# A change to a kernel

A Trainium2 kernel in raw Bass. Each change is traced through the code before it is run; then its result is given, and at the end why.

## The inputs

From the reference program:

~~~python
D_MODEL = 2048
BATCH = 1
SEQ = 256
DEPTH = 2
N_MIXERS = 2
N_HEADS = 16
HEAD_DIM = D_MODEL // N_HEADS
D_FF = 4 * D_MODEL
CONV_WIDTH = 3
Q_BLOCK = 128
N_ATTN_LAYERS = (DEPTH + 1) // 2
N_CONV_LAYERS = DEPTH // 2
N_MOD = 6
DEEPNORM_ALPHA = (2.0 * DEPTH) ** 0.25
DEEPNORM_BETA = (8.0 * DEPTH) ** -0.25
LN_EPS = 1e-5
MOD_INIT_SCALE = 0.1
kernel_name = "hybrid_stickbreak_shortconv_deepnorm_adaln"
_drawn_inputs = setup_inputs
def setup_inputs(seed: int = 0) -> dict:
    key = jax.random.key(seed)
    ks = jax.random.split(key, 20)
    d, f = D_MODEL, D_FF
    nrm = jax.random.normal
    x = nrm(ks[0], (BATCH, SEQ, d), jnp.float32)
    c = nrm(ks[1], (BATCH, d), jnp.float32)
    mod_w = nrm(ks[2], (DEPTH, d, N_MOD * d), jnp.float32) * (d ** -0.5) * MOD_INIT_SCALE
    mod_b = nrm(ks[3], (DEPTH, N_MOD * d), jnp.float32) * 0.01
    ln_g = 1.0 + 0.02 * nrm(ks[4], (DEPTH, 2, d), jnp.float32)
    ln_b = 0.02 * nrm(ks[5], (DEPTH, 2, d), jnp.float32)
    v_col_scale = jnp.concatenate([jnp.ones((2 * d,), jnp.float32),
                                   jnp.full((d,), DEEPNORM_BETA, jnp.float32)])
    attn_w_qkv = nrm(ks[6], (N_ATTN_LAYERS, d, 3 * d), jnp.float32) * (d ** -0.5) * v_col_scale
    attn_w_o = nrm(ks[7], (N_ATTN_LAYERS, d, d), jnp.float32) * (d ** -0.5) * DEEPNORM_BETA
    conv_w_in = nrm(ks[8], (N_CONV_LAYERS, d, 3 * d), jnp.float32) * (d ** -0.5)
    conv_w = nrm(ks[9], (N_CONV_LAYERS, CONV_WIDTH, d), jnp.float32) * (CONV_WIDTH ** -0.5)
    conv_b = nrm(ks[10], (N_CONV_LAYERS, d), jnp.float32) * 0.01
    conv_w_out = nrm(ks[11], (N_CONV_LAYERS, d, d), jnp.float32) * (d ** -0.5) * DEEPNORM_BETA
    mlp_w1 = nrm(ks[12], (DEPTH, d, f), jnp.float32) * (d ** -0.5) * DEEPNORM_BETA
    mlp_b1 = nrm(ks[13], (DEPTH, f), jnp.float32) * 0.01
    mlp_w2 = nrm(ks[14], (DEPTH, f, d), jnp.float32) * (f ** -0.5) * DEEPNORM_BETA
    mlp_b2 = nrm(ks[15], (DEPTH, d), jnp.float32) * 0.01
    return {"x": x, "c": c, "mod_w": mod_w, "mod_b": mod_b, "ln_g": ln_g, "ln_b": ln_b,
            "attn_w_qkv": attn_w_qkv, "attn_w_o": attn_w_o,
            "conv_w_in": conv_w_in, "conv_w": conv_w, "conv_b": conv_b, "conv_w_out": conv_w_out,
            "mlp_w1": mlp_w1, "mlp_b1": mlp_b1, "mlp_w2": mlp_w2, "mlp_b2": mlp_b2}
def setup_inputs(seed=0):
    import zlib
    import numpy as np
    out = dict(_drawn_inputs(seed))
    spreads = {}
    factors = {'mod_b': 5.646, 'conv_b': 8.0, 'mlp_b1': 8.0, 'mlp_b2': 5.372}
    for name, (base, spread) in spreads.items():
        noise = np.random.default_rng([zlib.crc32(name.encode()), seed]).standard_normal(out[name].shape)
        drawn = base * np.exp(spread * noise) if base else spread * noise
        out[name] = __import__('jax').numpy.asarray(drawn.astype(out[name].dtype))
    for name, factor in factors.items():
        out[name] = (out[name] * factor).astype(out[name].dtype)
    return out
~~~

## The kernel

This version passes the check below. Parts that the changes do not touch are left out, as marked.

~~~python
from contextlib import ExitStack
import numpy as np
import concourse.bass as bass
from concourse import mybir
F32 = mybir.dt.float32
F32R = mybir.dt.float32r
ALU = mybir.AluOpType
ACT = mybir.ActivationFunctionType
P = 128
CREDIT_RAW = 8
CREDIT_SPLIT = 4
CREDIT_BANKS = 2
CREDIT_STAGE = 2
SHIFT_M, SCALE_M, GATE_M, SHIFT_F, SCALE_F, GATE_F = range(6)
UNITS = 6
def build_trunk(nc, x, c, mod_w, mod_b, ln_g, ln_b, attn_w_qkv, attn_w_o,
                conv_w_in, conv_w, conv_b, conv_w_out, mlp_w1, mlp_b1, mlp_w2, mlp_b2, out):
    _, T, D = x.shape
    DEPTH = mod_w.shape[0]
    FF = mlp_w1.shape[2]
    KT = D // P
    TT = T // P
    HEADS = KT
    GC = 512
    GT = GC // P
    NCH = 8
    CK = KT // NCH
    NG = D // GC
    FC = FF // D
    SLOTS = 4
# ... lines 31 to 35 left out
    LNS = 2 * DEPTH
    assert DEPTH == 2 and T == 2 * P and KT == 16 and conv_w.shape[1] == 3
    W_O = 3 * NG
    W_MLP = [W_O + NG, 0]
    W_CIN = W_MLP[0] + 2 * NG * FC
    W_COUT = W_CIN + 3 * NG
    W_MLP[1] = W_COUT + NG
    W_END = W_MLP[1] + 2 * NG * FC
    W_TAIL = [W_O, W_CIN - NG, W_COUT, W_END - NG]
    N_CHUNKS = W_END * NCH
    S_CONV = NG * FC
    S_MLP = [0, S_CONV + 2 * NG]
    U_MLP = [0, NG * FC + 3 * NG]
    U_CIN = NG * FC
    UNIT_GROUPS = ([W_MLP[0] + f * 2 * NG + g for f in range(FC) for g in range(NG)]
                   + [W_CIN + i for i in range(3 * NG)]
                   + [W_MLP[1] + f * 2 * NG + g for f in range(FC) for g in range(NG)])
    QUADS = P // 32
    SWAP_DMAS = 16 * QUADS
    QUARTERS = KT // GT
# ... lines 56 to 61 stand in the diff
    CHUNKS = [(v, jj) for v, (_, _, jjs) in enumerate(VISITS) for jj in jjs]
    LAST_CHUNK = {v: n for n, (v, _) in enumerate(CHUNKS)}
    N_VISITS = len(VISITS)
    QC = QKV * PART_CH
    BANK0 = N_VISITS - W_O
    def goes_on(v):
        return LEADING <= v < 2 * LEADING or QKV + LEADING <= v < N_VISITS
    MODT = UNITS * KT
    RING = 5
    WIDE = 2 * GC
    WT = WIDE // P
    HALVES = D // WIDE
# ... lines 74 to 78 left out
    PAIRS = KT // 2
    START_TILES = 2 * PAIRS
    PART_OPS = 2 * PAIRS + 1
    def start_tiles(b):
        return slice(b * GT // 2, (b + 1) * GT // 2) if b < 2 else slice((b - 1) * GT, b * GT)
    def unit_of(b):
        return UNIT_ORDER[(b - STARTS) // HALVES], (b - STARTS) % HALVES
    def block_of(unit, half=HALVES - 1):
        return STARTS + HALVES * UNIT_ORDER.index(unit) + half
# ... lines 88 to 129 left out
    TURN_BEHIND = {5: (0,), 6: (1,), 7: (2, 3)}
# ... lines 131 to 141 left out
    def light_step(n):
        while True:
# ... lines 144 to 146 left out
            elif W_CIN <= w < W_COUT:
# ... lines 148 to 156 left out
    for n0, n1, b1 in ((N_MLP0 + 2 * NCH + 4, W_TAIL[1] * NCH + 12, block_of(UNITS + SCALE_F)),
# ... lines 158 to 163 left out
        for n in range(n0, n1):
# ... lines 165 to 167 left out
            if TILES_OF[n] and done % KT == 0:
                b = done // KT
                turn = light_step(n)
                part = light_step(turn + 1)
                TURN_AT[turn], PART_AT[part], FOLD_AT[part + 1 + NCH], MOD_AT[part + 8] = b, b, b, b
                if is_gate(b):
                    LINE_AT[part + 9 + NCH], ROW_AT[part + 11 + NCH] = b, b
# ... lines 175 to 182 left out
    V_LNB = V_LNG + LNS * KT
    V_CW = V_LNB + LNS * KT
# ... lines 185 to 188 left out
    with ctx:
        def sb(name, shape, dt=F32):
            return ctx.enter_context(nc.sbuf_tensor(name, shape, dt))
        def sem(name):
            return ctx.enter_context(nc.semaphore(name))
        with ExitStack() as early:
            q_t = early.enter_context(nc.sbuf_tensor("q_t", [P, KT, T], F32))
            k_t = early.enter_context(nc.sbuf_tensor("k_t", [P, KT, T], F32))
            v_tok = early.enter_context(nc.sbuf_tensor("v_tok", [P, TT, D], F32))
            early.enter_context(nc.sbuf_tensor("under_res", [P, TT, D], F32))
        with ExitStack() as early:
            early.enter_context(nc.sbuf_tensor("under_hid", [P, 2, KT, T], F32R))
            spare_high = early.enter_context(nc.sbuf_tensor("spare_high", [P, SPARES, CK, GC], F32R))
            spare_low = early.enter_context(nc.sbuf_tensor("spare_low", [P, SPARES, CK, GC], F32R))
# ... lines 203 to 205 left out
        res = sb("res", [P, TT, D])
        h_high = sb("h_high", [P, KT, T], F32R)
        h_low = sb("h_low", [P, KT, T], F32R)
        raw = sb("raw", [P, NCH, CK, GC])
        w_high = sb("w_high", [P, SLOTS, CK, GC], F32R)
        w_low = sb("w_low", [P, SLOTS, CK, GC], F32R)
        mod_raw = sb("mod_raw", [P, RING, WIDE])
        mod_acc = sb("mod_acc", [P, 2, WIDE])
        gate_row = sb("gate_row", [P, D])
# ... lines 215 to 232 left out
        coef = sb("coef", [P, LNS - 1, 3, KT])
# ... lines 234 to 238 left out
        stats = sb("stats", [P, TT, NG, 6])
# ... lines 240 to 244 left out
        moments = sb("moments", [P, TT, 2])
# ... lines 246 to 249 left out
        bank = [ctx.enter_context(nc.psum_tensor(f"bank{i}", [P, 512], F32)) for i in range(8)]
        mod_ps = bank[4]
        z_ps = [bank[(5, 6, 7, 0)[s % 4]] for s in range(HEADS - 1)] + [bank[4]]
        o_ps = [bank[2][:, 0:T], bank[3][:, 0:T]]
        x_ps = [bank[5], bank[6], bank[7], bank[4]]
        gate_ps = [bank[4], bank[7]]
        def turned_sums(b):
            return bank[4], bank[1 if b == HEADS_BLOCK else 7]
        c_ps = bank[5][:, 0:KT]
        def start_ps(v):
            return bank[2 * (v % 2)], bank[2 * (v % 2) + 1]
        def x_in_ps(k):
            return bank[5 + k % GT // 2][:, T * (k % 2):T * (k % 2 + 1)]
        def h0_pieces(b):
            if b == 0:
                return [(slice(k, k + 1), stage[:, 0, k:k + 1]) for k in range(GT // 2)]
# ... lines 266 to 271 left out
        c_turned = sem("c_turned")
        small_in = sem("small_in")
        x_in = sem("x_in")
        gate_in = sem("gate_in")
        rows_in = sem("rows_in")
        y_in = sem("y_in")
        consts = sem("consts")
        raw_in = [sem(f"raw_in{j}") for j in range(NCH)]
        mod_in = [sem(f"mod_in{r}") for r in range(RING)]
        raw_used = sem("raw_used")
        high_done = sem("high_done")
        chunk_mult = sem("chunk_mult")
        banks_free = sem("banks_free")
# ... lines 285 to 290 stand in the diff
        pads = sem("pads")
        hidden_high = sem("hidden_high")
        squared = sem("squared")
        mod_chain = sem("mod_chain")
        gate_upper = sem("gate_upper")
        gate_split = sem("gate_split")
        mod_sums = sem("mod_sums")
        mod_reduced = sem("mod_reduced")
        mod_done = sem("mod_done")
        gate_done = sem("gate_done")
        biases_in = sem("biases_in")
        mod_turned = sem("mod_turned")
# ... lines 303 to 307 left out
        gate_rows = sem("gate_rows")
# ... lines 309 to 324 left out
        ln_stat = sem("ln_stat")
        ln_chain = sem("ln_chain")
# ... lines 327 to 354 left out
        END = W_END - NG + NG - 1
        LAST = [w + NG - 1 for w in W_TAIL[:LNS - 1]]
        FIRST = [w + NG for w in W_TAIL[:LNS - 1]]
# ... lines 358 to 364 left out
        def free_after(n):
            w, j = divmod(n, NCH)
            if w == END:
# ... lines 368 to 373 left out
        def chunk_slots(n):
            if n // NCH == END and n % NCH < SLOTS:
                halves = [t[:, :, :].rearrange("p k t -> p (k t)").rearrange("p (s c n) -> p s c n", s=SLOTS, c=CK)
                          for t in (h_high, h_low)]
                return halves[0][:, n % SLOTS], halves[1][:, n % SLOTS]
            slot = slot_of(n)
            if slot >= SLOTS:
                return spare_high[:, slot - SLOTS], spare_low[:, slot - SLOTS]
            return w_high[:, slot], w_low[:, slot]
# ... lines 383 to 386 left out
        scaled = flat(gated[:, :, :])[:, 0:TT * GC].rearrange("p (t n) -> p t n", t=TT)
# ... lines 388 to 392 left out
        def turned_h(q):
            return sig_rows[:, q * GC:(q + 1) * GC].rearrange("p (m t) -> p m t", m=GT)
        def cols(g):
            return slice(g * GC, (g + 1) * GC)
        def toks(t):
            return slice(t * P, (t + 1) * P)
        block = ctx.enter_context(nc.Block())
        @block.sync
        def _(sp_):
            mod_units = mod_rows[0].rearrange("p k (u n) -> p k u n", n=D)
            def weights(w):
                if w < W_MLP[0]:
                    return wo_rows, 0, (w - W_O) * GC
                if W_CIN <= w < W_COUT:
                    n, g = divmod(w - W_CIN, NG)
                    return cin_rows, 0, (1, 2, 0)[n] * D + g * GC
                if W_COUT <= w < W_MLP[1]:
                    return cout_rows, 0, (w - W_COUT) * GC
                layer = int(w >= W_MLP[1])
                f, g = divmod(w - W_MLP[layer], 2 * NG)
                if g < NG:
                    return w1_rows[layer], 0, f * D + g * GC
                return w2_rows[layer], f * KT, (g - NG) * GC
            def load_chunk(n):
                if n < N_O:
                    v, jj = CHUNKS[n]
                    r, g, _ = VISITS[v]
                    k = r * GT + CK * jj
                    src = qkv_rows[:, k:k + CK, g * GC:(g + 1) * GC]
                else:
                    rows, k0, col = weights(n // NCH)
                    k = k0 + CK * (n % NCH)
                    src = rows[:, k:k + CK, col:col + GC]
                sp_.wait_ge(raw_used, n + 1)
                sp_.dma_start(raw[:, n % NCH, :, :], src).then_inc(raw_in[n % NCH], 16)
            def load_tiles(i0, i1):
                for i in range(i0, i1):
# ... lines 430 to 432 left out
                    if b == 0:
                        part, pair = divmod(i, PAIRS)
# ... lines 435 to 438 left out
                    elif b < QUARTERS:
                        sp_.dma_start(mod_raw[:, i % RING, :].rearrange("p (a n) -> p a n", a=2),
                                      mod_units[:, k, 0:2, b * GC:(b + 1) * GC]).then_inc(mod_in[i % RING], 16)
                    else:
                        unit, half = unit_of(b + 1)
# ... lines 444 to 448 left out
            sp_.dma_start(res[:, :, 0:GC], x_rows[:, :, 0:GC]).then_inc(x_in, 16)
# ... lines 450 to 454 left out
            for n in range(FIRST_STEP, N_HEADS + AHEAD):
                load_chunk(n)
                if n == X_LOAD:
                    sp_.dma_start(res[:, :, GC:D], x_rows[:, :, GC:D]).then_inc(x_in, 16)
# ... lines 459 to 486 left out
            def load_row(b):
                i = gates_turned(b) - 1
                sp_.wait_ge(line_out, 16 * (i + 1))
                sp_.wait_ge(banks_free, BANK0 + CREDIT_BANKS + W_TAIL[i // HALVES] + NG)
# ... lines 491 to 510 left out
            for t in range(TT):
                for q in range(NG) if t < TT - 1 else (2, 1, 0, 3):
# ... lines 513 to 518 left out
                    sp_.dma_start(o_rows[:, t, cols(q)], res[:, t, cols(q)]).then_inc(out_dma, 16)
            sp_.wait_ge(out_dma, 16 * NG * TT)
        @block.gpsimd
        def _(pool):
# ... lines 523 to 540 left out
            def coefficients(n):
                half = n % 2
# ... lines 543 to 559 left out
            for q in BY_POOL:
                rows = res[:, TT - 1, cols(q)]
                pool.wait_ge(rows_in, 32 * LNS)
                pool.wait_ge(out_scaled, 1)
                pool.tensor_tensor(rows, rows, b_last[:, cols(q)], ALU.add).then_inc(out_pool, 1)
        COEF_DONE = [4 * (n + 1) for n in range(LNS - 1)]
        @block.scalar
        def _(act):
# ... lines 568 to 576 left out
            for b, parts in enumerate(batches):
                row = 0 if b else KT
                for part in parts:
                    n = part.shape[0]
                    act.dma_start(vrow[row:row + n, b, :], part).then_inc(small_in, 16)
# ... lines 582 to 586 left out
            act.activation(vec[:, 0:V_CW], bank[7][:, 0:V_CW], ACT.Copy).then_inc(turned_out, 1)
            act.activation(vec[:, V_CW:V_ALL], bank[6][:, 0:V_ALL - V_CW], ACT.Copy).then_inc(turned_out, 1)
            def load_gate_biases():
                for i, unit in enumerate(GATES):
                    col = unit % UNITS * D
                    src = mod_b[unit // UNITS, col:col + D]
# ... lines 593 to 595 left out
                    else:
                        act.dma_start(gate_row[:, :], src.partition_broadcast(P)).then_inc(gate_in, 16)
# ... lines 598 to 605 left out
            def high(n):
# ... lines 607 to 613 left out
                act.wait_ge(chunk_mult, free_after(n) + 1 + CREDIT_SPLIT)
                act.activation(chunk_slots(n)[0], raw[:, n % NCH], ACT.Copy).then_inc(high_done, 1)
            def highs(w, late=None, first=SLOTS, late_at=SLOTS + 2):
# ... lines 617 to 622 left out
                act.wait_ge(chunk_mult, w * NCH + (CREDIT_SPLIT + NCH))
# ... lines 624 to 633 left out
            def visit_banks(v):
                r, g, _ = VISITS[v]
                if g >= QK:
                    rows = v_tok[:, :, cols(g - QK)]
                    return [(start_ps(v)[t][:, :], rows[:, t, :]) for t in range(TT)]
                rows = flat((q_t, k_t)[g // NG][:, g % NG * GT:(g % NG + 1) * GT, :])
                return [(start_ps(v)[b][:, :], rows[:, b * 2 * T:(b + 1) * 2 * T]) for b in range(2)]
            def take_out(v):
                act.wait_ge(chunk_mult, LAST_CHUNK[v] + 1 + CREDIT_SPLIT)
# ... lines 643 to 652 left out
            def make_h0(b):
                act.wait_ge(cond_dve, b + 4)
                act.wait_ge(turned, 5 + max(b, 1))
                for ks, rows in h0_pieces(b):
# ... lines 657 to 660 left out
                    act.activation(h_high[:, ks, :], rows, ACT.Copy).then_inc(h0_high, 1)
# ... lines 662 to 715 left out
            def root(n, t):
                i = n * TT + t
                var, r = roots[:, t, 0:1], roots[:, t, 1:2]
                act.wait_ge(ln_chain, 5 * i + 2)
# ... lines 720 to 797 left out
            act.wait_ge(ln_chain, 5 * (n * TT + t) + 5)
# ... lines 799 to 803 left out
            for q in BY_PE:
                act.wait_ge(out_mult, q + 1)
                act.activation(res[:, t, cols(q)], bank[4 + q][:, :], ACT.Copy).then_inc(out_copied, 1)
        @block.vector
        def _(dve):
            dve.nop().then_inc(raw_used, CREDIT_RAW)
            dve.nop().then_inc(post_done, CREDIT_STAGE)
            dve.wait_ge(cond_act, 1)
            dve.tensor_scalar(cond[:, 0, :], cond[:, 0, :], 1.0, None, ALU.add).then_inc(cond_dve, 1)
# ... lines 813 to 815 left out
            dve.tensor_tensor(cond[:, 1, :], cond[:, 0, :], c_ps, ALU.mult).then_inc(cond_dve, 1)
            dve.wait_ge(cond_dve, 3)
            def add_tiles(i0, i1):
                for i in range(i0, i1):
                    b, k = divmod(i, KT)
                    rows = mod_raw[:, i % RING, :]
                    dve.wait_ge(mod_in[i % RING], tile_loaded(i))
                    if b == 0:
                        part, pair = divmod(i, PAIRS)
                        sums = [mod_acc[:, part, 0:GC], mod_acc[:, part, GC:WIDE]]
                        for a in range(2):
                            k = 2 * pair + a
                            if pair == 0:
                                dve.tensor_scalar(sums[a], rows[:, a * GC:(a + 1) * GC], cond[:, 1, k:k + 1], None,
                                                  ALU.mult).then_inc(mod_chain, 1)
                            else:
                                dve.wait_ge(mod_chain, chained(i - 1) - 1 + a)
                                dve.scalar_tensor_tensor(out=sums[a], in0=rows[:, a * GC:(a + 1) * GC],
                                                         scalar=cond[:, 1, k:k + 1], in1=sums[a],
                                                         op0=ALU.mult, op1=ALU.add).then_inc(mod_chain, 1)
                        if pair == PAIRS - 1:
                            dve.wait_ge(mod_chain, chained(i))
                            dve.tensor_tensor(sums[0], sums[0], sums[1], ALU.add).then_inc(mod_chain, 1)
                        continue
                    acc = mod_acc[:, (b + 1) % 2, :]
                    if k == 0:
                        dve.tensor_scalar(acc, rows, cond[:, 1, k:k + 1], None, ALU.mult).then_inc(mod_chain, 1)
                    else:
                        dve.wait_ge(mod_chain, chained(i - 1))
                        dve.scalar_tensor_tensor(out=acc, in0=rows, scalar=cond[:, 1, k:k + 1], in1=acc,
                                                 op0=ALU.mult, op1=ALU.add).then_inc(mod_chain, 1)
            def write_block(b):
                dve.wait_ge(mod_sums, b + 1)
                if not is_gate(b) and b > 1:
                    for i, ps in enumerate(turned_sums(b)):
                        dve.tensor_reduce(sums[:, i * GT:(i + 1) * GT], ps[:, :].rearrange("p (m n) -> p m n", m=GT),
                                          mybir.AxisListType.X, ALU.add).then_inc(mod_reduced, 1)
                    dve.wait_ge(mod_reduced, 2 * reduced(b))
                if b < STARTS:
# ... lines 855 to 857 left out
                    for part, unit in ((0, SHIFT_M), (1, SCALE_M)):
                        t = unit * KT + ks.start
                        dve.tensor_tensor(mod[:, t:t + n], (sums if b > 1 else mod_ps)[:, n * part:n * (part + 1)],
                                          vec[:, V_MODB + t:V_MODB + t + n], ALU.add).then_inc(mod_done, 1)
# ... lines 862 to 865 left out
                unit, half = unit_of(b)
                if is_gate(b):
                    dve.wait_ge(gate_in, 16 * (GATES.index(unit) + 1))
                    for i in range(2):
                        row = gate_row[:, half * WIDE + i * GC:half * WIDE + (i + 1) * GC]
                        dve.tensor_tensor(row, row, gate_ps[i][:, :], ALU.add).then_inc(gate_done, 1)
                    return
                t = unit * KT + half * WT
                dve.tensor_tensor(mod[:, t:t + WT], sums[:, 0:WT], vec[:, V_MODB + t:V_MODB + t + WT],
                                  ALU.add).then_inc(mod_done, 1)
# ... lines 876 to 884 left out
            def sum_parts(b):
                dve.wait_ge(mod_turned, b - TURNED + 1)
                dve.tensor_reduce(part_sums[:, :], turned_parts[:, :].rearrange("p (n j) -> p n j", j=32),
                                  mybir.AxisListType.X, ALU.add).then_inc(parts_summed, 1)
            def finish_sums(b):
                i = b - TURNED
                unit, half = unit_of(b)
                dve.wait_ge(fold_in, 16 * QUADS * (i + 1))
                dve.tensor_reduce(sums[:, 0:WT], folded[:, :, :].rearrange("p a m -> p m a"),
                                  mybir.AxisListType.X, ALU.add).then_inc(fold_used, 1)
                dve.wait_ge(fold_used, i + 1)
                if is_gate(b):
# ... lines 897 to 899 left out
                    dve.tensor_tensor(gate_cols[:, :], sums[:, 0:WT], gate_bias[:, GATES.index(unit) - 1, half],
                                      ALU.add).then_inc(gate_formed, 1)
                    return
                t = unit * KT + half * WT
                dve.tensor_tensor(mod[:, t:t + WT], sums[:, 0:WT], vec[:, V_MODB + t:V_MODB + t + WT],
                                  ALU.add).then_inc(mod_done, 1)
            def gate_ready(n):
                if n:
                    dve.wait_ge(gate_rows, 16 * HALVES * n)
                else:
                    dve.wait_ge(gate_done, 2 * HALVES)
            def low_h0(b):
                pieces = h0_pieces(b)
                for i, (ks, rows) in enumerate(pieces):
                    dve.wait_ge(h0_high, H0_PIECES[b] - len(pieces) + i + 1)
                    dve.tensor_tensor(h_low[:, ks, :], rows, h_high[:, ks, :].bitcast(F32), ALU.subtract
                                      ).then_inc(h0_done, 1)
            def low(n):
                dve.wait_ge(high_done, n + 1)
                high, low_ = chunk_slots(n)
                dve.tensor_tensor(low_, raw[:, n % NCH], high.bitcast(F32), ALU.subtract).then_inc(raw_used, 1)
            def step(n):
                low(n)
# ... lines 923 to 949 left out
            low(0)
            low_h0(0)
            for n in range(1, LEADING):
                add_tiles(start_tile(n), start_tile(n + 1))
                low(n)
# ... lines 955 to 959 left out
            def softplus(s):
# ... lines 961 to 963 left out
                dve.scalar_tensor_tensor(out=sp[s % 3], in0=z_ps[s][:, 0:ZC], scalar=0.0,
                                         in1=soft[s % 2], op0=ALU.max, op1=ALU.add).then_inc(att_sp, 1)
# ... lines 966 to 970 left out
            for s in range(LEAD, STEPS + 1):
# ... lines 972 to 980 left out
                add_tiles(head_tile, head_tile + HEAD_TILES.get(s, 0))
                head_tile += HEAD_TILES.get(s, 0)
            def take(n, g, t):
                w = W_TAIL[n] + g
                if g == NG - 1 and t == 0:
                    dve.wait_ge(half_mult, n + 1)
                else:
                    dve.wait_ge(chunk_mult, w * NCH + CREDIT_SPLIT + NCH)
                gate_ready(n)
                ins = dve.scalar_tensor_tensor(out=scaled[:, t, :], in0=gate_row[:, cols(g)], scalar=1.0,
                                               in1=bank[2 * (g % 2) + t][:, :], op0=ALU.add, op1=ALU.mult)
                if t == 0:
                    ins.then_inc(ln_tmp, 1)
                    dve.wait_ge(ln_tmp, n * NG + g + 1)
                else:
                    ins.then_inc(banks_free, 1)
                    dve.wait_ge(banks_free, BANK0 + CREDIT_BANKS + w + 1)
                rows = res[:, t, cols(g)]
                if n % 2 == 0:
                    ins = dve.scalar_tensor_tensor(out=rows, in0=rows, scalar=ALPHA, in1=scaled[:, t, :],
                                                   op0=ALU.mult, op1=ALU.add)
                else:
                    ins = dve.tensor_tensor(rows, rows, scaled[:, t, :], ALU.add)
# ... lines 1004 to 1016 stand in the diff
                dve.wait_ge(ln_chain, first + 2)
            def newton(n, t):
                first = 5 * (n * TT + t)
                var, r, a = (roots[:, t, i:i + 1] for i in range(3))
                dve.wait_ge(root_act, 2 * (n * TT + t + 1))
                dve.scalar_tensor_tensor(out=a, in0=r, scalar=r, in1=var, op0=ALU.mult, op1=ALU.mult
                                         ).then_inc(ln_chain, 1)
                dve.wait_ge(ln_chain, first + 3)
                dve.tensor_scalar(a, a, -0.5, 1.5, ALU.mult, ALU.add).then_inc(ln_chain, 1)
                dve.wait_ge(ln_chain, first + 4)
                dve.tensor_tensor(r, r, a, ALU.mult).then_inc(ln_chain, 1)
                dve.wait_ge(ln_chain, first + 5)
            def normalise(n, t, q):
                dve.tensor_scalar(res[:, t, cols(q)], res[:, t, cols(q)], moments[:, t, 0:1], roots[:, t, 1:2],
                                  ALU.subtract, ALU.mult).then_inc(xn_done, 1)
            def low_h(n, t, q):
                dve.wait_ge(h_high_done, h_highs(n, t, q))
                hs = slice(q * GT, (q + 1) * GT)
                dve.tensor_tensor(h_low[:, hs, toks(t)], turned_h(q), h_high[:, hs, toks(t)].bitcast(F32),
                                  ALU.subtract).then_inc(h_done, 1)
            def residual(n, i):
                rows = res[:, i // HALVES % TT, i % HALVES * WIDE:(i % HALVES + 1) * WIDE]
                part = slice(i % HALVES * WIDE, (i % HALVES + 1) * WIDE)
                dve.wait_ge(rows_in, 32 * (n + 1))
                dve.wait_ge(xn_turned, (n + 1) * TT * NG)
                if i < TT * HALVES:
                    ins = dve.tensor_tensor(rows, rows, g_row[:, part], ALU.mult)
                else:
                    dve.wait_ge(res_done, 2 * TT * HALVES * n + i - TT * HALVES + 1)
                    ins = dve.tensor_tensor(rows, rows, b_row[:, part], ALU.add)
                ins.then_inc(res_done, 1)
            def tail(n, before=None):
                w0 = W_TAIL[n]
# ... lines 1050 to 1052 left out
                for j in range(SLOTS, NCH):
                    step(last + j)
                    if j == (HELD - 1 if n < LNS - 1 else NCH - 1):
                        take_both(n, NG - 2)
                take(n, NG - 1, 0)
                if n == LNS - 1:
# ... lines 1059 to 1068 left out
                take(n, NG - 1, 1)
# ... lines 1070 to 1086 left out
            def turn_quads(u):
# ... lines 1088 to 1090 left out
                dve.wait_ge(chunk_mult, w * NCH + CREDIT_SPLIT + NCH)
                for t in range(TT):
                    ins = dve.transpose(turned_quads.rearrange("p c (m t s) -> p t m c s", m=GT, t=TT)[:, t],
                                        bank[2 * (u % 2) + t][:, :].rearrange("p (m s c) -> p m c s", m=GT, c=QUADS))
                ins.then_inc(banks_free, 1)
            def turned_hidden(layer, f, g):
                dve.wait_ge(hidden_high, f * NG + g + layer * NG * FC + 1)
                high = hid_high[:, g * GT:(g + 1) * GT, :].bitcast(F32)
                dve.tensor_tensor(by_quads(hid_low[:, g * GT:(g + 1) * GT, :]), feat, by_quads(high), ALU.subtract
                                  ).then_inc(post_done, 1)
            def gather(layer, g):
                n = 2 * layer + 1
                gate_ready(n)
                for t in range(TT):
                    rows = res[:, t, cols(g)]
                    dve.scalar_tensor_tensor(out=scaled[:, t, :], in0=gate_row[:, cols(g)], scalar=1.0,
                                             in1=y_tok[:, t, cols(g)], op0=ALU.add, op1=ALU.mult
                                             ).then_inc(pre_tmp, 1)
                    dve.wait_ge(pre_tmp, (layer * NG + g) * TT + t + 1)
                    dve.scalar_tensor_tensor(out=rows, in0=rows, scalar=ALPHA, in1=scaled[:, t, :],
                                             op0=ALU.mult, op1=ALU.add)
# ... lines 1112 to 1120 left out
            def down_group(layer, f, g):
# ... lines 1122 to 1124 left out
                dve.wait_ge(chunk_mult, w * NCH + CREDIT_SPLIT + NCH)
                for t in range(TT):
                    yt = y_tok[:, t, cols(g)]
                    ins = dve.tensor_tensor(yt, yt, bank[2 * (g % 2) + t][:, :], ALU.add)
# ... lines 1129 to 1138 left out
            def turned_conv(i):
# ... lines 1140 to 1145 left out
                if i >= 2 * NG:
                    hg = hid_high[:, g * GT:(g + 1) * GT, :]
                    dve.tensor_tensor(feat, feat, by_quads(y[:, g * GT:(g + 1) * GT, :]), ALU.mult).then_inc(conv_c, 1)
# ... lines 1149 to 1157 left out
                for m in range(GT):
                    ins = dve.tensor_tensor(gated[:, m, 2:T + 2].rearrange("p (t a s) -> p t a s", t=TT, a=QUADS),
                                            feat[:, m * TT:(m + 1) * TT],
                                            y[:, g * GT + m, :].rearrange("p (t a s) -> p t a s", t=TT, a=QUADS),
                                            ALU.mult)
                ins.then_inc(conv_step, 1)
                steps_ = 1 + 2 * GT
                for tap in (2, 1, 0):
                    for m in range(GT):
# ... lines 1167 to 1169 left out
                        src = gated[:, m, tap:tap + T]
                        dve.wait_ge(conv_step, g * steps_ + (1 if tap == 2 else 1 + (1 - tap) * GT + m + 1))
                        if tap == 2:
                            dve.tensor_scalar(yt, src, vec[:, at:at + 1], vec[:, cb:cb + 1], ALU.mult,
                                              ALU.add).then_inc(conv_step, 1)
                        else:
                            ins = dve.scalar_tensor_tensor(out=yt, in0=src, scalar=vec[:, at:at + 1], in1=yt,
                                                           op0=ALU.mult, op1=ALU.add)
                            if tap == 1:
                                ins.then_inc(conv_step, 1)
                ins.then_inc(post_done, 1)
            for i in range(3 * NG):
                steps(W_CIN + i, None, (lambda: turned_conv(i - 1)) if i else None, SLOTS + 2,
                      (lambda k: residual(1, k)) if i == 1 else None, SLOTS if i else NCH)
                turn_quads(U_CIN + i)
            tail(2, lambda: turned_conv(3 * NG - 1))
            mlp(1)
            n = LNS - 1
# ... lines 1188 to 1194 stand in the diff
                    rows = res[:, t, cols(q)]
                    dve.scalar_tensor_tensor(out=rows, in0=rows, scalar=mean, in1=g_last[:, cols(q)],
                                             op0=ALU.subtract, op1=ALU.mult).then_inc(out_mean, 1)
                    if q == 0:
                        newton(n, t)
                    if t == TT - 1 and q in BY_PE + BY_POOL:
                        continue
                    dve.wait_ge(out_mean, t * NG + q + 1)
                    dve.scalar_tensor_tensor(out=rows, in0=rows, scalar=r, in1=b_last[:, cols(q)],
                                             op0=ALU.mult, op1=ALU.add).then_inc(out_done, 1)
        @block.tensor
        def _(pe):
            pe.nop().then_inc(chunk_mult, CREDIT_SPLIT)
# ... lines 1208 to 1211 left out
            rows = [KT + MODT, MODT, 2 * LNS * KT, 4 * KT, DEPTH * FF // P]
            at = [0, KT + MODT, V_LNG, 0, V_B1 - V_CW]
            for b, n in enumerate(rows):
                dst = bank[7 if b < 3 else 6]
                pe.transpose(dst[:, at[b]:at[b] + n], vrow[0:n, b, :], ident[0:n, 0:n]).then_inc(turned, 1)
            def turn_x(q):
# ... lines 1218 to 1223 left out
                for k in range(GT * q, GT * (q + 1)):
                    for t in range(TT):
                        ins = pe.transpose(x_in_ps(k)[:, toks(t)], res[:, t, k * P:(k + 1) * P], ident[:])
                ins.then_inc(turned, 1)
            turn_x(0)
            def feature_row(dsts, k, wh, wl, first, last):
                for m in range(GT):
                    c = slice(m * P, (m + 1) * P)
                    dst = dsts[m // 2][:, T * (m % 2):T * (m % 2 + 1)]
                    pe.matmul(dst, wh[:, c], h_high[:, k, :], start=first and m % 2 == 0, stop=False,
                              skip_group_check=True)
                    pe.matmul(dst, wh[:, c], h_low[:, k, :], start=False, stop=False, skip_group_check=True)
                    ins = pe.matmul(dst, wl[:, c], h_high[:, k, :], start=False, stop=last,
                                    skip_group_check=True)
                return ins
            def token_row(par, t, k, wh, wl, high, low, first, last):
                dst, c = bank[2 * par + t][:, :], slice(t * P, (t + 1) * P)
                pe.matmul(dst, high[:, k, c], wh, start=first, stop=False, skip_group_check=True)
                pe.matmul(dst, high[:, k, c], wl, start=False, stop=False, skip_group_check=True)
                return pe.matmul(dst, low[:, k, c], wh, start=False, stop=last, skip_group_check=True)
            def token_high(par, t, k, wh, wl, high):
                dst, c = bank[2 * par + t][:, :], slice(t * P, (t + 1) * P)
                pe.matmul(dst, high[:, k, c], wh, start=False, stop=False, skip_group_check=True)
                pe.matmul(dst, high[:, k, c], wl, start=False, stop=False, skip_group_check=True)
            def token_low(par, t, k, wh, low):
                return pe.matmul(bank[2 * par + t][:, :], low[:, k, t * P:(t + 1) * P], wh, start=False,
                                 stop=k == KT - 1, skip_group_check=True)
            def sum_mod(b):
# ... lines 1252 to 1256 left out
                if is_gate(b):
                    for i in range(2):
                        pe.matmul(gate_ps[i][:, :], ones[:], gate_high[:, cols(i)], start=True, stop=False)
                        ins = pe.matmul(gate_ps[i][:, :], ones[:], gate_low[:, cols(i)], start=False, stop=True)
                elif b > 1:
                    for t in range(WT):
                        dst = turned_sums(b)[t // GT][:, t % GT * P:(t % GT + 1) * P]
                        ins = pe.transpose(dst, acc[:, t * P:(t + 1) * P], ident[:])
# ... lines 1265 to 1273 left out
            def scores(s):
# ... lines 1275 to 1277 left out
                elif s >= 4:
                    pe.wait_ge(att_a, s - 3)
                pe.matmul(z[:, 0:T], k_t[:, s, 0:P], q_t[:, s, :], start=True, stop=False,
                          skip_group_check=True)
                pe.matmul(z[:, T:ZC], k_t[:, s, P:T], q_t[:, s, P:T], start=False, stop=False,
                          skip_group_check=True)
                pe.matmul(z[:, 0:ZC].rearrange("p (b q) -> p b q", b=3)[:, 0:3:2, :], masked[:],
                          neg_tri[:].unsqueeze(1).broadcast_to([P, 2, P]), start=False, stop=True,
                          skip_group_check=True).then_inc(att_z, 1)
            def sums(a):
                z, m = z_ps[a], sp[a % 3]
                pe.wait_ge(att_sp, a + 1)
                pe.matmul(z[:, 0:T], neg_tri[:].bitcast(F32), m[:, 0:T], start=False, stop=False, skip_group_check=True)
                pe.matmul(z[:, P:T], neg_ones[:], m[:, T:ZC], start=False, stop=False, skip_group_check=True)
                pe.matmul(z[:, T:ZC], neg_tri[:].bitcast(F32), m[:, T:ZC], start=False, stop=True,
                          skip_group_check=True).then_inc(att_cum, 1)
            def output(o):
                dst = o_ps[o % 2]
# ... lines 1296 to 1300 left out
                pe.matmul(dst, v_tok[:, 0, o * P:(o + 1) * P], probs[:, o % 3, 0:T],
                          start=True, stop=False, skip_group_check=True)
                pe.matmul(dst[:, P:T], v_tok[:, 1, o * P:(o + 1) * P], probs[:, o % 3, T:ZC],
                          start=False, stop=True, skip_group_check=True).then_inc(att_o, 1)
            sum_mod(0)
            for n, (v, jj) in enumerate(CHUNKS):
# ... lines 1307 to 1309 left out
                pe.wait_ge(raw_used, CREDIT_RAW + n + 1)
                wh, wl = w_high[:, n % SLOTS], w_low[:, n % SLOTS]
                for kk in range(CK):
                    k = CK * jj + kk
                    pe.wait_ge(h0_done, k + 1 if r == 0 and jj == 0 else H0_PIECES[r + 1])
                    begins, ends = r == 0 and k == 0, k == GT - 1
                    if g < QK:
                        ins = feature_row(start_ps(v), r * GT + k, wh[:, kk, :], wl[:, kk, :], begins, ends)
                    else:
                        for t in range(TT):
                            ins = token_row(v % 2, t, r * GT + k, wh[:, kk, :], wl[:, kk, :], h_high, h_low,
                                            begins, ends)
                ins.then_inc(chunk_mult, 1)
# ... lines 1323 to 1326 left out
                    turn_x(n // QC + 1)
                if n in SCORES_AT:
                    if SCORES_AT[n] == LEAD - 1:
                        sums(0)
                        pe.wait_ge(mod_reduced, 2 * reduced(HEADS_BLOCK - 1))
                    scores(SCORES_AT[n])
            pe.wait_ge(banks_free, BANK0 + CREDIT_BANKS + W_O - 1)
            def chunk(w, par, j, tiles, high, low):
                pe.wait_ge(raw_used, w * NCH + CREDIT_RAW + j + 1)
                wh, wl = chunk_slots(w * NCH + j)
                for kk in range(CK):
                    for t in tiles:
# ... lines 1339 to 1344 stand in the diff
                for j in range(whole):
                    if ready:
                        ready(j)
                    chunk(w, par, j, range(TT), high, low).then_inc(chunk_mult, 1)
                    sum_after(w * NCH + j)
                for j in range(whole, NCH):
                    ready_high(j)
                    pe.wait_ge(raw_used, w * NCH + CREDIT_RAW + j + 1)
                    wh, wl = chunk_slots(w * NCH + j)
                    for kk in range(CK):
                        for t in range(TT):
                            token_high(par, t, CK * j + kk, wh[:, kk, :], wl[:, kk, :], high)
                for j in range(whole, NCH):
                    ready(j)
                    wh, wl = chunk_slots(w * NCH + j)
                    for kk in range(CK):
                        for t in range(TT):
                            ins = token_low(par, t, CK * j + kk, wh[:, kk, :], low)
                    ins.then_inc(chunk_mult, 1)
                    sum_after(w * NCH + j)
            def last_group(n, par, high, low, ready=None):
                w = W_TAIL[n] + NG - 1
                pe.wait_ge(banks_free, w + BANK0 + 1)
                alone = 0 if w == END else NCH - HELD
                for j in range(alone):
                    if ready:
                        ready(j)
                    chunk(w, par, j, range(TT), high, low).then_inc(chunk_mult, 1)
                    sum_after(w * NCH + j)
                for j in range(alone, NCH):
                    if ready:
# ... lines 1376 to 1385 stand in the diff
                    pe.wait_ge(xn_done, i + 1)
                    if i >= NG:
                        pe.wait_ge(x_free, i - NG + 1)
                    for m in range(GT):
                        at = (q * GT + m) * P
                        ins = pe.transpose(x_ps[i % NG][:, m * P:(m + 1) * P], res[:, t, at:at + P], ident[:])
                    ins.then_inc(xn_turned, 1)
            def first_group(n):
                w = W_TAIL[n] + NG
                pe.wait_ge(banks_free, w + BANK0 + 1)
                for t in range(TT):
                    for j in range(SLOTS):
                        pe.wait_ge(h_done, h_lows(n, t, j * CK // GT))
                        ins = chunk(w, 0, j, (t,), h_high, h_low)
                        if t:
                            ins.then_inc(chunk_mult, 1)
                        elif j == SLOTS - 2:
                            turn_xn(n, 1, range(NG))
                for j in range(SLOTS, NCH):
                    pe.wait_ge(h_done, h_lows(n, 1, j * CK // GT))
                    chunk(w, 0, j, range(TT), h_high, h_low).then_inc(chunk_mult, 1)
# ... lines 1407 to 1417 left out
            def o_ready(j):
                pe.wait_ge(att_lo, CK * (j + 1))
# ... lines 1420 to 1423 left out
            def tail(n, high, low, ready, first_ready, ready_high=None):
                w0 = W_TAIL[n]
                for g in range(NG - 1):
                    group(w0 + g, g % 2, high, low, ready if g else first_ready, None if g else ready_high)
                last_group(n, (NG - 1) % 2, high, low, ready)
                if n < LNS - 1:
                    first_group(n)
            def mlp(layer):
                w0, s0 = W_MLP[layer], S_MLP[layer]
                for f in range(FC):
# ... lines 1434 to 1437 left out
                    def ready(j):
                        pe.wait_ge(post_done, sf + CREDIT_STAGE + CK * j // GT + 1)
                    def ready_high(j):
                        pe.wait_ge(hidden_high, (layer * FC + f) * NG + CK * j // GT + 1)
# ... lines 1442 to 1449 left out
            def conv_ready(j):
                pe.wait_ge(post_done, CREDIT_STAGE + S_CONV + NG + CK * j // GT + 1)
            def conv_ready_high(j):
                pe.wait_ge(conv_c, 2 * (CK * j // GT + 1))
            tail(2, hid_high, hid_low, conv_ready, conv_ready, conv_ready_high)
            mlp(1)
            pe.wait_ge(rows_in, 32 * LNS)
            for q in BY_PE:
                pe.matmul(bank[4 + q][:, :], ident[:], b_last[:, cols(q)], start=True, stop=False)
            pe.wait_ge(diag_done, 1)
            for q in BY_PE:
                pe.wait_ge(out_mean, (TT - 1) * NG + q + 1)
                pe.matmul(bank[4 + q][:, :], root_diag, res[:, TT - 1, cols(q)], start=False, stop=True
# ... lines 1463 to 1479 left out
~~~

## The check

Each version is built for the chip and then run in the instruction-level simulator with its race detector on. The run must end, and the outputs must be finite and agree with the reference within bounds. A version can fail by a data race, a semaphore race, a deadlock, NaN or inf, wrong values, a read of memory that it has not written, or a refusal by the build. The simulator fills memory that was never written with NaN and refuses most reads of bytes that still belong to an earlier tile.

## Change 1, to the kernel above

~~~diff
--- before.py
+++ after.py
@@ -56,6 +56,7 @@
     PART_CH = GT // CK
     QK, QKV = 2 * NG, 3 * NG
     LEADING = 6
+    SPLIT_CH = 2
     VISITS = ([(0, g, (0,)) for g in range(LEADING)] + [(0, g, (1,)) for g in range(LEADING)]
               + [(0, g, (0, 1)) for g in range(LEADING, QKV)]
               + [(r, g, (0, 1)) for r in range(1, QUARTERS) for g in range(QKV)])
@@ -285,6 +286,9 @@
         parts_out = sem("parts_out")
         post_done = sem("post_done")
         half_mult = sem("half_mult")
+        last_half = sem("last_half")
+        last_tmp = sem("last_tmp")
+        last_res = sem("last_res")
         swapped = sem("swapped")
         y_copied = sem("y_copied")
         lifted = sem("lifted")
@@ -1004,13 +1008,37 @@
                 ins.then_inc(ln_res, 1)
                 dve.wait_ge(ln_res, (n * NG + g) * TT + t + 1)
                 dve.bn_stats(stats[:, t, g, :], rows).then_inc(ln_stat, 1)
+            def take_half(half):
+                n, g, t = LNS - 1, NG - 1, TT - 1
+                c = slice(g * GC + half * GC // 2, g * GC + (half + 1) * GC // 2)
+                part = slice(half * GC // 2, (half + 1) * GC // 2)
+                if half:
+                    dve.wait_ge(chunk_mult, (W_TAIL[n] + g) * NCH + CREDIT_SPLIT + NCH)
+                else:
+                    dve.wait_ge(last_half, 1)
+                    gate_ready(n)
+                dve.scalar_tensor_tensor(out=scaled[:, t, part], in0=gate_row[:, c], scalar=1.0,
+                                         in1=bank[2 * (g % 2) + t][:, part], op0=ALU.add, op1=ALU.mult
+                                         ).then_inc(last_tmp, 1)
+                dve.wait_ge(last_tmp, half + 1)
+                rows = res[:, t, c]
+                dve.tensor_tensor(rows, rows, scaled[:, t, part], ALU.add).then_inc(last_res, 1)
+                dve.wait_ge(last_res, half + 1)
+                if half:
+                    dve.bn_stats(stats[:, t - 1, NG - 1, :], rows).then_inc(ln_stat, 1)
+                else:
+                    dve.bn_stats(stats[:, t, g, :], rows).then_inc(last_tmp, 1)
             def take_both(n, g):
                 for t in range(TT):
                     take(n, g, t)
             def variance(n, t):
                 first = 5 * (n * TT + t)
                 dve.wait_ge(ln_stat, (n + 1) * NG * TT - (TT - 1 - t))
-                dve.bn_aggr(moments[:, t, :], stats[:, t].rearrange("p g s -> p (g s)")).then_inc(ln_chain, 1)
+                pieces = stats[:, :, :, :].rearrange("p t g s -> p (t g s)")[:, t * NG * 6:(t + 1) * NG * 6]
+                if n == LNS - 1 and t == TT - 1:
+                    pieces = stats[:, :, :, :].rearrange("p t g s -> p (t g s)")[:, (t * NG - 1) * 6:(t + 1) * NG * 6]
+                    dve.wait_ge(last_tmp, 3)
+                dve.bn_aggr(moments[:, t, :], pieces).then_inc(ln_chain, 1)
                 dve.wait_ge(ln_chain, first + 1)
                 dve.tensor_scalar(roots[:, t, 0:1], moments[:, t, 1:2], EPS, 1.0, ALU.add, ALU.mult
                                   ).then_inc(ln_chain, 1)
@@ -1188,7 +1216,8 @@
             dve.wait_ge(rows_in, 32 * LNS)
             for t in range(TT):
                 if t:
-                    take(n, NG - 1, t)
+                    take_half(0)
+                    take_half(1)
                 variance(n, t)
                 mean, r = moments[:, t, 0:1], roots[:, t, 1:2]
                 for q in range(NG):
@@ -1339,6 +1368,18 @@
                         k = CK * j + kk
                         ins = token_row(par, t, k, wh[:, kk, :], wl[:, kk, :], high, low, k == 0, k == KT - 1)
                 return ins
+            def chunk_half(w, par, j, half, high, low):
+                pe.wait_ge(raw_used, w * NCH + CREDIT_RAW + j + 1)
+                wh, wl = chunk_slots(w * NCH + j)
+                t, c = TT - 1, slice(half * GC // 2, (half + 1) * GC // 2)
+                dst, toks_ = bank[2 * par + t][:, c], slice(t * P, (t + 1) * P)
+                for kk in range(CK):
+                    k = CK * j + kk
+                    pe.matmul(dst, high[:, k, toks_], wh[:, kk, c], start=False, stop=False, skip_group_check=True)
+                    pe.matmul(dst, high[:, k, toks_], wl[:, kk, c], start=False, stop=False, skip_group_check=True)
+                    ins = pe.matmul(dst, low[:, k, toks_], wh[:, kk, c], start=False, stop=k == KT - 1,
+                                    skip_group_check=True)
+                return ins
             def group(w, par, high, low, ready=None, ready_high=None):
                 pe.wait_ge(banks_free, w + BANK0 + 1)
                 whole = NCH - PART_CH if ready_high else NCH
@@ -1376,10 +1417,20 @@
                         ready(j)
                     ins = chunk(w, par, j, (0,), high, low)
                 ins.then_inc(half_mult, 1)
+                if w == END:
+                    for j in range(NCH - SPLIT_CH):
+                        chunk(w, par, j, (1,), high, low).then_inc(chunk_mult, 1)
+                    for half in range(2):
+                        for j in range(NCH - SPLIT_CH, NCH):
+                            ins = chunk_half(w, par, j, half, high, low)
+                            if half:
+                                ins.then_inc(chunk_mult, 1)
+                        if not half:
+                            ins.then_inc(last_half, 1)
+                    return
                 for j in range(alone, NCH):
                     chunk(w, par, j, (1,), high, low).then_inc(chunk_mult, 1)
-                    if n < LNS - 1:
-                        turn_xn(n, 0, TURN_BEHIND.get(j, ()))
+                    turn_xn(n, 0, TURN_BEHIND.get(j, ()))
             def turn_xn(n, t, parts):
                 for q in parts:
                     i = (n * TT + t) * NG + q
~~~

### Trace

1. The diff, in order.
- `SPLIT_CH = 2` is a constant for the last group.
- Three semaphores are added: `last_half`, `last_tmp`, `last_res`.
- `take_half(half)` is a DVE routine. It touches `scaled[:, 1, part]`, `gate_row`, `bank[3]`, `res[:, 1, c]` and `stats`, and increments the semaphores `last_tmp`, `last_res`, `ln_stat`.
- `variance` now builds `pieces` from flattened `stats`, with five pieces for the last token tile of the last norm, and waits on `last_tmp` at 3.
- The final loop calls `take_half(0)` and `take_half(1)` in place of `take(n, NG - 1, t)`.
- `chunk_half` is a PE routine that writes half of the columns of `bank[2 * par + 1]`.
- `last_group` gets an END branch with its own `chunk_mult` and `last_half` increments, and the `if n < LNS - 1` guard before `turn_xn` is dropped.

2. Constants. D = 2048, GC = 512, NG = 4, CK = 2, NCH = 8, TT = 2, LNS = 4. For n = 3 and g = 3, `w = W_END - NG + 3 = END` and `par = 1`, so t = 0 uses bank 2 and t = 1 uses bank 3. Half 0 is columns 0:256 and half 1 is columns 256:512 of bank 3.

3. PE order at END. The loop bound `alone` is 0, so all eight chunks for t = 0 go to bank 2, then `half_mult`. Next j = 0..5 run for t = 1 over the full 512 columns. At j = 0, k = 0, `first` is true, so the `has_written` bits of bank 3 are cleared once. Then half 0 runs j = 6, 7 (k = 12..15), the last matmul increments `last_half`, and half 1 runs j = 6, 7 over columns 256:512.
Does the missing `start` hurt? Both halves have bits set by the first six chunks, so `start=False` accumulates. Each half receives k = 0..15 exactly once with all three products. The arithmetic is right.

4. Increments on `chunk_mult`. Six come from the whole chunks and two from half 1, which is eight, the same as before. `take_half(1)` waits for `END * 8 + 4 + 8`, which only the final half-1 matmul reaches. That count closes. The dropped guard is harmless: n = 3 is the only n with w == END, and that branch returns.

5. Question: what does DVE read while PE is in half 1? `take_half(0)` waits `dve.wait_ge(last_half, 1)`, and then reads `in1=bank[2 * (g % 2) + t][:, part]`, which is bank 3, columns 0:256, all 128 partitions. `last_half` is incremented by the last half-0 matmul. PE does not wait for anything from DVE afterwards: the half-1 `chunk_half` calls wait only on `raw_used` at j = 6, 7, which half 0 has already satisfied. So twelve matmuls write bank 3, columns 256:512, with nothing ordering them against the DVE read of the same bank.
The columns are disjoint, but the Trainium skill's PSUM page states that two engines touching one bank and 32-partition quadrant at once raise `PSUM_COLLISION`, disjoint columns included, and that the guard must be by bank and quadrant rather than by address. All four quadrants are shared here. The pair overlaps as soon as DVE is waiting at `last_half`, which is the change's purpose. This is a PSUM bank conflict.

6. Second question: do the `last_tmp` values match their waits? Increments in DVE order:
- half 0 `scalar_tensor_tensor`: 1;
- half 0 `bn_stats`: 2;
- half 1 `scalar_tensor_tensor`: 3.
In half 0 the wait `half + 1` = 1 is met by the product itself. In half 1 the wait is `half + 1` = 2. That value is already reached by half 0's `bn_stats`, before half 1's product completes. The next instruction, `dve.tensor_tensor(rows, rows, scaled[:, t, part], ALU.add)`, therefore reads `scaled[:, 1, 256:512]` with no wait on the instruction that writes it.
The VectorE page says that the pipeline flush does not make a same-engine read-after-write safe, and that a tail can be read stale. No instruction stands between the two. This is an unordered write and read on every schedule, independent of PE timing. The increments come from one in-order queue, so the value 2 has a single meaning; the fault is a missing order on the bytes rather than an ambiguous semaphore.

7. The `last_res` count. The half 0 add gives 1 and the half 1 add gives 2, and the waits are `half + 1`. Each `bn_stats` follows its own add. That is sound.

8. `stats` reuse. Half 1 writes `stats[:, 0, 3, :]`. Its earlier reader is `bn_aggr` for t = 0, whose `ln_chain` completion is waited on by `dve.wait_ge(ln_chain, first + 1)` in `variance(n, 0)`, ahead of `take_half`. Half 0 writes `stats[:, 1, 3, :]`, whose reader in norm 2 is long finished.
The pieces for t = 1 are elements (4 - 1) * 6 = 18 to 48: thirty elements, five records, of widths 256, 512, 512, 512, 256. They cover the row's 2048 columns once. The Trainium skill does not say how records of unequal width are weighed; the race does not depend on it.

9. Waits before the final `bn_aggr`. `ln_stat` must reach 32; half 1's `bn_stats` supplies the missing increment. `last_tmp` at 3 comes after half 0's `bn_stats` in the queue. Both counts are reachable, so there is no hang there.

10. Increments removed with `take(3, 3, 1)`: one `banks_free` and one `ln_res`. The printed `banks_free` waits reach at most group END's `w + BANK0 + 1`, which earlier groups serve, and `load_row` stays with earlier tails. No printed later wait needs either; left-out lines are not guessed at.

11. Operand legality. The DVE product takes one PSUM input and SBUF for the rest, at legal offsets. The 256-column matmul output stays in one bank. `gate_ready(n)` is called in half 0 and covers half 1 as well.

12. Weighing. Two unordered accesses were found. The certain one is the half-1 add reading `scaled` under a wait met by half 0's `bn_stats`. The other, met earlier in time, is DVE reading bank 3 while PE still writes its other half. Both are data races, so the forecast is that the race detector reports one, most likely the bank 3 conflict or the `scaled` read, before any value comparison.

Verdict before the run: it fails with a data race (chance of passing: 4 in 100).

### Result

The version failed with a data race.

~~~text
PsumBankConflict: PSUM bank conflict (core 0): DVE READ(bank3) and the earlier PE WRITE(bank3) both use PSUM bank 3, partitions 0-31, and nothing orders them: the earlier instruction is PE instruction #10330 and engine DVE is only synchronized with PE instructions through #10318.
Prior Instruction I-22282 :  PE Matmult out=[dt.float32@bank3_set+256:[[512, 128], [1, 256]]] in=[dt.float32r@w_high_set+3840:[[4096, 128], [1, 256]], dt.float32r@hid_low_set+3968:[[4096, 128], [1, 128]]] start_tensor_calc=False stop_tensor_calc=True tile_size=(128, 128) tile_position=(0, 0)  update:S[chunk_mult]++1
Current Instruction I-10277 : DVE TensorScalarPtr wait:S[gate_rows]>=96 out=[dt.float32@gated_set+512:[[1032, 128], [1, 256]]] in=[dt.float32@gate_row_set+1536:[[2048, 128], [1, 256]], 1, dt.float32@bank3_set:[[512, 128], [1, 256]]] op0=AluOpType.add reverse0=False op1=AluOpType.mult reverse1=False apply_transpose=False is_tensor_scalar_addr=False is_scalar_tensor_tensor=True is_tensor_tensor_scan=False negate_second_output=False  update:S[last_tmp]++1
~~~

## Trying a fix

Step 5 found it: PE #10330, the last half-1 matmul, writes bank 3 from column 256, twelve past #10318, to which `last_half` synchronizes DVE. Half 1 gets another bank throughout; bank 1 is guarded by `banks_free`. Step 6's slip needs `last_tmp` at 3 in half 1.

~~~diff
--- before.py
+++ after.py
@@ -57,5 +57,4 @@
     QK, QKV = 2 * NG, 3 * NG
     LEADING = 6
-    SPLIT_CH = 2
     VISITS = ([(0, g, (0,)) for g in range(LEADING)] + [(0, g, (1,)) for g in range(LEADING)]
               + [(0, g, (0, 1)) for g in range(LEADING, QKV)]
@@ -1019,7 +1018,7 @@
                     gate_ready(n)
                 dve.scalar_tensor_tensor(out=scaled[:, t, part], in0=gate_row[:, c], scalar=1.0,
-                                         in1=bank[2 * (g % 2) + t][:, part], op0=ALU.add, op1=ALU.mult
+                                         in1=bank[2 * (g % 2 - half) + t][:, part], op0=ALU.add, op1=ALU.mult
                                          ).then_inc(last_tmp, 1)
-                dve.wait_ge(last_tmp, half + 1)
+                dve.wait_ge(last_tmp, 2 * half + 1)
                 rows = res[:, t, c]
                 dve.tensor_tensor(rows, rows, scaled[:, t, part], ALU.add).then_inc(last_res, 1)
@@ -1373,8 +1372,8 @@
                 wh, wl = chunk_slots(w * NCH + j)
                 t, c = TT - 1, slice(half * GC // 2, (half + 1) * GC // 2)
-                dst, toks_ = bank[2 * par + t][:, c], slice(t * P, (t + 1) * P)
+                dst, toks_ = bank[2 * (par - half) + t][:, c], slice(t * P, (t + 1) * P)
                 for kk in range(CK):
                     k = CK * j + kk
-                    pe.matmul(dst, high[:, k, toks_], wh[:, kk, c], start=False, stop=False, skip_group_check=True)
+                    pe.matmul(dst, high[:, k, toks_], wh[:, kk, c], start=k == 0, stop=False, skip_group_check=True)
                     pe.matmul(dst, high[:, k, toks_], wl[:, kk, c], start=False, stop=False, skip_group_check=True)
                     ins = pe.matmul(dst, low[:, k, toks_], wh[:, kk, c], start=False, stop=k == KT - 1,
@@ -1419,8 +1418,7 @@
                 ins.then_inc(half_mult, 1)
                 if w == END:
-                    for j in range(NCH - SPLIT_CH):
-                        chunk(w, par, j, (1,), high, low).then_inc(chunk_mult, 1)
                     for half in range(2):
-                        for j in range(NCH - SPLIT_CH, NCH):
+                        pe.wait_ge(banks_free, w + BANK0 + 1 + half)
+                        for j in range(NCH):
                             ins = chunk_half(w, par, j, half, high, low)
                             if half:
~~~

Half 0 fills bank 3 and half 1 fills bank 1, each starting at k = 0, so DVE's first read shares no bank with PE's writes. The added wait, `END + BANK0 + 2`, is met by `take_both(3, 2)`, which needs nothing from half 1. `chunk_mult` still gains eight. The product wait becomes 1, then 3. The remaining risks are a left-out use of bank 1 and how `bn_aggr` weighs unequal records; both seem small. Chance of passing: 85 in 100.

The patched version passed the check.

The pass confirms the patched version as a whole; neither mend was tested alone, and it was not run on a chip. The bank change and the `last_tmp` count cure the faults. DVE's half 0 may still run beside PE's half 1. Given up is the shared pass over the first six chunks, now issued as two 256-column halves. The half-0 `banks_free` wait merely repeats the one opening `last_group`.

## Why change 1 failed

The Trainium skill's PSUM page gives the deciding rule: two engines must be ordered by bank and quadrant, and disjoint columns still conflict. Before the change, `take` read bank 3 only after `chunk_mult` covered all eight chunks of the group, and a wait on its own `banks_free` increment stood between product and add.

A chip would be harmed too if the accesses overlap: the page measures `PSUM_COLLISION` and wrong reads for a TensorE write against a VectorE read.

The trace in hindsight. Step 5 decided it. Step 10 is false in "reach at most group END's `w + BANK0 + 1`": `take(3, 2, 1)` waits for `BANK0 + CREDIT_BANKS + w + 1` with w = END - 1, which is END + BANK0 + 2. Its own increment meets it, so the step's conclusion stands, and the patched version's half-1 wait rests on that same increment.

Step 6's second fault is real by the code, but the failing run stopped earlier and did not show it; in the patched version half 1 waits for 3, which only its own product supplies. The unequal record widths of step 8 remain in the patched version, which agreed with the reference.

To carry over. When a PSUM accumulation is split by columns so that VectorE or ScalarE can start on one part early, check that TensorE writes no other column of that bank and quadrant after the semaphore that the reading engine waits on, unless a wait holds that write until that engine has read.
